# A change to a kernel

A Trainium2 kernel in Tile. Each change is traced through the code before it is run; then its result is given, and at the end why.

## The inputs

From the reference program:

~~~python
D_MODEL = 1024
BATCH = 1
SEQ = 256
DEPTH = 2
D_FF = 2816
DEEPNORM_ALPHA = (2.0 * DEPTH) ** 0.25
DEEPNORM_BETA = (8.0 * DEPTH) ** -0.25
LN_EPS = 1e-5
RMS_EPS = 1e-6
CONV_K = 4
GDN_QK_HEADS = 4
GDN_V_HEADS = 8
GDN_DK = 128
GDN_DV = 128
GDN_CHUNK = 64
GDN_QK_W = GDN_QK_HEADS * GDN_DK
GDN_V_W = GDN_V_HEADS * GDN_DV
GDN_CONV_DIM = 2 * GDN_QK_W + GDN_V_W
SSD_D_INNER = D_MODEL
SSD_HEADDIM = 64
SSD_HEADS = SSD_D_INNER // SSD_HEADDIM
SSD_GROUPS = 2
SSD_STATE = 128
SSD_CHUNK = 128
SSD_CONV_DIM = SSD_D_INNER + 2 * SSD_GROUPS * SSD_STATE
HYB_IN = GDN_CONV_DIM + GDN_V_W + 2 * GDN_V_HEADS + SSD_D_INNER + SSD_CONV_DIM + SSD_HEADS
HYB_OUT = GDN_V_W + SSD_D_INNER
NSA_HEADS = 16
NSA_GROUPS = 2
NSA_DK = 64
NSA_DV = 64
ROPE_DIM = NSA_DK // 4
ROPE_THETA = 500000.0
CMP_LEN = 32
CMP_STRIDE = 16
CMP_HIDDEN = 256
SEL_LEN = 64
SEL_TOPK = 8
SEL_LOCAL = 2
FORCE_SCORE = 1e4
WINDOW = 512
Q_BLOCK = 128
kernel_name = 'hybrid_gdn_ssd_nsa_macaron_deepnorm'
~~~

The reference program's inputs, by name, type and shape:

~~~text
x: float32 [1, 256, 1024]
positions: int32 [1, 256]
ln_g: float32 [2, 3, 1024]
ln_b: float32 [2, 3, 1024]
ffn_w_in: float32 [2, 2, 1024, 5632]
ffn_w_out: float32 [2, 2, 2816, 1024]
hyb_w_in: float32 [1, 1024, 5664]
gdn_conv_w: float32 [1, 4, 2048]
gdn_a_log: float32 [1, 8]
gdn_dt_bias: float32 [1, 8]
gdn_norm_w: float32 [1, 128]
ssd_conv_w: float32 [1, 4, 1536]
ssd_conv_b: float32 [1, 1536]
ssd_a_log: float32 [1, 16]
ssd_dt_bias: float32 [1, 16]
ssd_d: float32 [1, 16]
ssd_norm_w: float32 [1, 1024]
hyb_w_out: float32 [1, 2048, 1024]
nsa_w_in: float32 [1, 1024, 1840]
nsa_cmp_pos: float32 [1, 2, 32, 64]
nsa_cmp_w1: float32 [1, 2, 2048, 256]
nsa_cmp_w2: float32 [1, 2, 256, 64]
nsa_w_out: float32 [1, 1024, 1024]
~~~

## The kernel

This version passes the check below. Parts that the changes do not touch are left out, as marked.

~~~python
import math
from contextlib import ExitStack
import numpy as np
import concourse.bass as bass
import concourse.tile as tile
from concourse import mybir
F32 = mybir.dt.float32
F32R = mybir.dt.float32r
I32 = mybir.dt.int32
AF = mybir.ActivationFunctionType
OP = mybir.AluOpType
AX = mybir.AxisListType.X
AX2 = mybir.AxisListType.XY
PSUM = bass.MemoryType.PSUM
P = 128
T = 256
D = 1024
KD = D // P
DFF = 2816
ALPHA = (2.0 * 2) ** 0.25
LN_EPS = 1e-5
RAW, M4 = 4, 36
CAPS = {
    "raw": (RAW, "SB"), "m4": (M4, "SB"), "x": (2, "SB"),
    "cv": (3, "SB"),
    "dr": (1, bass.MemoryType.DRAM),
    "ps": (2, bass.MemoryType.PSUM), "mp": (2, bass.MemoryType.PSUM), "acc": (4, bass.MemoryType.PSUM),
}
QUOTAS = {"M": None, "S": (8, 8), "Z": (4, 4), "L": (4, 4), "G": (4, 4), "P": (5, 5), "Q": (5, 5), "D": (4, 4), "W": (12, 24), "R": (8, 8)}
KEPT = ("L", "G")
SHARE = {"tensor": 1.0}
NSA_SB = (("acc",), ("acc", "ps"), ("ps",), ("ps",))
FIRST_BASE, FIRST_STEP, FIRST_X = 36, (2, 2), 1024
CATCH = 1
W_HYB, W_NSA = (60.0, 140.0, 25.0, 40.0, 15.0), (50.0, 60.0, 80.0, 10.0)
KEEP_WARM = 5500
PATTERN = ["RRRSRSRR", "RSRRSRR", "RSRRSRR", "RSRRSRR"]
def H3(t, h):
    return t.rearrange("p (h t) -> p h t", h=h)
DEBUG = None
TRACE = None
class Tl:
    def __init__(self, tag, shape, dtype, name, stream, quota, space):
        self.tag, self.shape, self.dtype, self.name = tag, list(shape), dtype, name
        self.stream, self.quota, self.space = stream, quota, space
        self.real = None
        self.acc = []
        self.left = 0
        self.end = 0.0
        self.order = None
        self.slot_free = None
        self.readers = {}
    def view(self):
        n = 1
        for s in self.shape[1:]:
            n *= s
        return V(self, (), 0, self.shape[0], np.arange(n, dtype=np.int32).reshape(self.shape[1:]), self.dtype)
class V:
    def __init__(self, t, chain, p0, p1, ids, dtype):
        self.t, self.chain, self.p0, self.p1, self.ids, self.dtype = t, chain, p0, p1, ids, dtype
    @property
    def shape(self):
        return [self.p1 - self.p0] + list(self.ids.shape)
    def _new(self, step, ids, p0=None, p1=None, dtype=None):
        return V(self.t, self.chain + (step,), self.p0 if p0 is None else p0, self.p1 if p1 is None else p1, ids,
                 dtype or self.dtype)
    def __getitem__(self, key):
        k = key if isinstance(key, tuple) else (key,)
        a, b, st = k[0].indices(self.p1 - self.p0)
        assert st == 1
        return self._new(("get", key), self.ids[k[1:]], self.p0 + a, self.p0 + b)
    def rearrange(self, pat, **sizes):
        def toks(s):
            out, cur = [], None
            for w in s.replace("(", " ( ").replace(")", " ) ").split():
                if w == "(":
                    cur = []
                elif w == ")":
                    out.append(cur)
                    cur = None
                elif cur is None:
                    out.append([w])
                else:
                    cur.append(w)
            return out
        left, right = (toks(s) for s in pat.split("->"))
        assert left[0] == right[0] and len(left[0]) == 1
        dims = {}
        for grp, n in zip(left[1:], self.ids.shape, strict=True):
            known = 1
            free = None
            for w in grp:
                if w in sizes:
                    dims[w] = sizes[w]
                    known *= sizes[w]
                else:
                    assert free is None
                    free = w
            if free is not None:
                dims[free] = n // known
        names = [w for g in left[1:] for w in g]
        x = self.ids.reshape([dims[w] for w in names])
        x = x.transpose([names.index(w) for g in right[1:] for w in g])
        shape = []
        for g in right[1:]:
            n = 1
            for w in g:
                n *= dims[w]
            shape.append(n)
        return self._new(("re", pat, sizes), x.reshape(shape))
    def to_broadcast(self, shape):
        return self._new(("bc", list(shape)), np.broadcast_to(self.ids, shape[1:]))
    def spread(self, n):
        v = self._new(("all", n), self.ids)
        v.n = n
        return v
    def bitcast(self, dt):
        return self._new(("bit", dt), self.ids, dtype=dt)
# ... lines 119 to 135 left out
class Plan:
    SEM = 150.0
    LAT = {"tensor": dict(tensor=0.0, vector=197.0, scalar=197.0, gpsimd=224.0, sync=250.0),
# ... lines 139 to 141 left out
    LATE = 84.0
    SWITCH = 1300.0
    def __init__(self):
        self.ops = []
        self.tiles = []
        self.base = 0
        self.gate = None
        for e in ("tensor", "vector", "scalar", "gpsimd", "sync"):
            setattr(self, e, _Eng(self, e))
    def tile(self, tag, shape, dtype, name, stream="", quota=None, space="SB"):
        t = Tl(tag, shape, dtype, name, stream, quota, space)
        self.tiles.append(t)
        return t.view()
# ... lines 155 to 203 left out
    def price(self, op, eng, fn, args, kw):
        def n(a):
            return a.ids.size
        ps = lambda a: isinstance(a, V) and a.t.space == bass.MemoryType.PSUM
        if eng == "tensor":
# ... lines 209 to 211 left out
            N, M = r.ids.size, l.ids.size
# ... lines 213 to 221 left out
        N = n(args[0]) if isinstance(args[0], V) else n(args[1])
        if isinstance(args[1] if len(args) > 1 else None, V):
            N = max(N, n(args[1]))
# ... lines 225 to 250 left out
    def latency(self, op, eng, to):
        late = eng == "tensor" and not op.quad and op.args[1].dtype != F32R and op.args[2].ids.size <= P
        return self.LAT[eng][to] + (self.LATE if late and to != "tensor" else 0.0)
    @staticmethod
    def quadrant(op):
        l, r = op.args[1:3]
        return l.p1 - l.p0 <= 64 or (op.fn != "transpose" and l.dtype != F32R and l.ids.size <= 64)
    @staticmethod
    def port(eng, fn, args):
        if eng == "gpsimd":
            return fn in ("tensor_tensor", "tensor_copy") and args[-1] is not OP.pow
        if eng != "vector":
            return False
        sb = [isinstance(a, V) and a.t.space == "SB" for a in args]
        if fn == "tensor_tensor":
            return sb[1] and sb[2]
        if fn == "scalar_tensor_tensor":
            return sb[1] and sb[3]
        return fn in ("tensor_copy", "tensor_scalar") and sb[0] and sb[1]
    TURN = 150.0
    TABLES = {"Exp": "exp", "Silu": "silu", "Sin": "silu"}
# ... lines 272 to 312 left out
        def pending_before(tag, stream, idx):
            for k, q in queues.items():
                if k[0] == tag and k[1] != stream and k[1] not in KEPT and heads[k] < len(q) and q[heads[k]].order < idx:
                    return True
            return False
        def release_ready(op):
            for e in [op.eng] + [a[0] for a in (op.alts or [])]:
                ready[e].append(op)
# ... lines 321 to 346 left out
        def try_tag(tag):
            n = -1
            while n != len(granted):
                n = len(granted)
                for k in queues:
                    if k[0] == tag:
                        try_alloc(k)
        def deps_done(op):
            for t in list(op.alloc or []):
                if t.slot_free is not None:
                    op.alloc.remove(t)
                    op.ready = max(op.ready, t.slot_free)
            if op.alloc:
                for t in op.alloc:
                    blocked[(t.tag, t.stream)].setdefault(id(t), []).append(op)
                for tag in {t.tag for t in op.alloc}:
                    try_tag(tag)
            else:
                release_ready(op)
# ... lines 366 to 434 left out
                    if l.dtype == F32R and run:
                        c += 28.0 if run > 1 else 13.0
                    run = 0
                tick = int(st / 3413.3)
                if tick < 4 and activity.get(tick - 1, 0) < 3060:
                    c *= 2
                cols = r.ids.size * (1 if fn == "matmul" and l.dtype == F32R else 4) * (l.p1 - l.p0) / 128
                activity[tick] = activity.get(tick, 0) + cols
                recent.append((st, cols))
                if len(recent) > 400:
                    del recent[:200]
            if e == "scalar" and op.table:
                table = op.table
            if self.port(eng, fn, args):
                port = st + c
            op.start = st
            if fn == "dma_start":
                dma_free = max(dma_free, st + 1300) + op.nbytes / 360.0
                op.end = dma_free + 600
                free[e] = st + c
            else:
                op.end = st + c
                free[e] = st + c
            order.append((eng, fn, args, kw))
            op.fn, op.eng = fn, eng
            left -= 1
            for s in op.succ:
                lat = 400.0 if fn == "dma_start" else self.latency(op, eng, s.eng)
                s.ready = max(s.ready, op.end + lat)
                s.ndep -= 1
                if s.ndep == 0:
                    deps_done(s)
            for t in op.banks:
                t.readers[eng] = op.end
            for t in op.tiles:
                t.left -= 1
                t.end = max(t.end, op.end + self.SEM)
                if t.left == 0:
                    free_slots[t.tag].append(t.end)
                    live[(t.tag, t.stream)] -= 1
                    try_tag(t.tag)
        self.span = max(op.end for op in ops)
        return order
    table_pen = 400
    turn_pen = 1000000
    def emit(self, tc, pools, order):
        nc = tc.nc
        count = 0
        with tc.manual_schedule():
            for eng, fn, args, kw in order:
                def res(a):
                    nonlocal count
                    if not isinstance(a, V):
                        return a
                    t = a.t
                    if t.real is None:
                        pool, bufs = pools[t.tag]
                        count += 1
                        t.real = pool.tile(t.shape, t.dtype, name=f"{t.name}_{count}", tag=t.tag)
                    return a.real()
                r = getattr(getattr(nc, eng), fn)(*[res(a) for a in args], **{k: res(a) for k, a in kw.items()})
                if DEBUG is not None:
                    DEBUG(r, eng, fn, args)
class _Eng:
    def __init__(self, plan, name):
        self._plan, self._name = plan, name
    def __getattr__(self, fn):
        return lambda *args, **kw: self._plan.add(self._name, fn, args, kw)
class _Gate:
    def __init__(self, plan, idx):
        self.plan, self.idx = plan, idx
    def __enter__(self):
        self.plan.gate = self.idx
    def __exit__(self, *a):
        self.plan.gate = None
class K:
    NT = 2
    LAG = 5
    HOME = ("raw", "raw")
    RSTREAM = "R"
    BY_DMA = ("T1", "T2", "T3", "T4")
    def __init__(self, plan, ins, caps):
        self.nc = self.plan = plan
        self.i = ins
        self.caps = caps
        self.consts()
    def one(self, shape, name, dtype=F32, bufs=1):
        tag = "c_" + name
        self.caps.setdefault(tag, (bufs, "SB"))
        return self.plan.tile(tag, shape, dtype, name, stream="")
    def sm(self, shape, name, bufs=1, dtype=F32):
        n = 1
        for s in shape[1:]:
            n *= s
        if self.arena is None or self.arena[1] + n > 1024:
            self.arena = [self.m4(1024, "arena"), 0]
        t, o = self.arena
        self.arena[1] += n
        v = t[:shape[0], o:o + n]
        if dtype != F32:
            v = v.bitcast(dtype)
        if len(shape) > 2:
            names = "abcdef"[:len(shape) - 1]
            v = v.rearrange(f"p ({' '.join(names)}) -> p {' '.join(names)}", **dict(zip(names, shape[1:])))
        return v
    def m4(self, n, name, stream="M", dtype=F32):
        quota = QUOTAS[stream]
        return self.plan.tile("m4", [P, 1024], dtype, name, stream=stream, quota=quota)[:, :n]
    def pair(self, name):
        t = self.plan.tile("cv", [P, 2 * T], F32, name)
        return t[:, :T], t[:, T:]
    def bank(self, tag):
        return self.plan.tile(tag, [P, 512], F32, tag, space=bass.MemoryType.PSUM)
    def consts(self):
        nc = self.nc
        self.ones = self.one([P, P], "ones")
        nc.gpsimd.memset(self.ones, 1.0)
        def sel(name, op, cm, cj):
            m = self.one([P, P], name)
            nc.gpsimd.affine_select(m, self.ones, pattern=[[cj, P]], compare_op=op, fill=0.0, base=0,
                                    channel_multiplier=cm)
            return m
        self.zeros = self.one([P, P], "zeros")
        nc.gpsimd.memset(self.zeros, 0.0)
        self.ident = sel("ident", OP.is_equal, 1, -1)
        self.m_le = sel("m_le", OP.is_ge, -1, 1)
        self.m_lt = sel("m_lt", OP.is_gt, -1, 1)
        self.m_gt = sel("m_gt", OP.is_gt, 1, -1)
        self.mhalf = self.one([P, 1], "mhalf")
        nc.vector.memset(self.mhalf, -0.5)
    def copy(self, out, in_):
        self.plan.add("scalar", "activation", (out, in_, AF.Copy), {}, alts=[("vector", "tensor_copy", (out, in_), {})])
    def zero(self, t):
        n = int(t.ids.size) // P
        if len(t.shape) == 3:
            t = t.rearrange("p a b -> p (a b)")
        self.nc.sync.dma_start(H3(t, n), self.zeros[:, None, :].to_broadcast([P, n, P]))
    def split(self, hi, lo, src):
        self.copy(hi, src)
        self.nc.vector.tensor_tensor(lo, src, hi.bitcast(F32), OP.subtract)
    def unit(self, srcs, parts):
        raw = self.plan.tile("raw", [P, 2048], F32, "raw", stream="W")
        for dst, src in srcs:
            self.nc.sync.dma_start(dst(raw), src)
        out = []
        for f in parts:
            v = f(raw)
            n = int(v.ids.size)
            shape = v.shape
            hi = self.m4(n, "whi", "W", F32R)
            lo = self.m4(n, "wlo", "W", F32R)
            if len(shape) == 3:
                hi, lo = (t.rearrange("p (a b) -> p a b", a=shape[1]) for t in (hi, lo))
            self.split(hi, lo, v)
            out.append((hi, lo))
        return out
    def unit_cols(self, w, c0, n):
        v3 = lambda r: r[:, :KD * n].rearrange("p (k n) -> p k n", k=KD)
        parts = [lambda r, e=e: v3(r)[:, :, e * P:(e + 1) * P] for e in range(n // P)]
        return self.unit([(v3, w[:, :, c0:c0 + n])], parts)
    def unit_rows(self, w, k0, nk, c0, n):
        v3 = lambda r: r[:, :nk * n].rearrange("p (k n) -> p k n", k=nk)
        g = min(nk, 1024 // n)
        out = self.unit([(v3, w[:, k0:k0 + nk, c0:c0 + n])],
                        [lambda r, e=e: v3(r)[:, e:e + g, :] for e in range(0, nk, g)])
        return [(hi[:, k, :], lo[:, k, :]) for hi, lo in out for k in range(g)]
    def tok_weights(self, w, c0, n):
        nk = 2048 // n
        out = []
        for k0 in range(0, KD, nk):
            out += self.unit_rows(w, k0, min(nk, KD), c0, n)
        return out
    def pair_weights(self, w, c0, c1, n):
        out = []
        for k0 in range(0, KD, 4):
            raw = self.plan.tile("raw", [P, 2048], F32, "raw", stream="W")
            step = FIRST_STEP[k0 // 4] if self.first else 4
            self.first = self.first and k0 == 0
            for e in range(0, 4, step):
                for g, c in enumerate((c0, c1)):
# ... lines 615 to 623 left out
    def mm3(self, out, a, b, start, stop, **kw):
        (ah, al), (bh, bl) = a, b
        mm = self.nc.tensor.matmul
        mm(out, ah, bh, start=start, stop=False, **kw)
        mm(out, ah, bl, start=False, stop=False, **kw)
        mm(out, al, bh, start=False, stop=stop, **kw)
    def new_x(self, name="x"):
        t = self.plan.tile("x", [P, KD, 2, 2, P], F32R, "x", stream="")
        return [t[:, :, 0], t[:, :, 1], t]
# ... lines 633 to 646 left out
    def xk(self, x, k):
        return tuple(x[e][:, k].rearrange("p b t -> p (b t)") for e in range(2))
    def xb(self, x, b, k):
        return x[0][:, k, b, :], x[1][:, k, b, :]
    def proj_two(self, x, ws, tags):
        out = [self.bank(tag) for tag in tags]
        mm = self.nc.tensor.matmul
        for ps, w in zip(out, ws):
            for k in range(KD):
                mm(ps, w[0][:, k, :], x[2][:, k].rearrange("p h b t -> p (h b t)"), start=k == 0, stop=False)
        for ps, w in zip(out, ws):
            for k in range(KD):
                mm(ps[:, :T], w[1][:, k, :], self.xk(x, k)[0], start=False, stop=k == KD - 1)
        return out
    def add_two(self, out, ps):
        self.nc.scalar.activation(out, ps[:, T:], AF.Copy)
        self.nc.vector.tensor_tensor(out, ps[:, :T], out, OP.add)
    def two_steps(self, x, w, ps):
        mm = self.nc.tensor.matmul
        for k in range(KD):
            mm(ps, w[0][:, k, :], x[2][:, k].rearrange("p h b t -> p (h b t)"), start=k == 0, stop=False)
            yield
        for k in range(KD):
            mm(ps[:, :T], w[1][:, k, :], self.xk(x, k)[0], start=False, stop=k == KD - 1)
            yield
    def proj_steps(self, x, w, ps):
        for k in range(KD):
            self.mm3(ps, (w[0][:, k, :], w[1][:, k, :]), self.xk(x, k), k == 0, k == KD - 1)
            yield
# ... lines 676 to 696 left out
    def proj_tok(self, x, b, w, ps):
        for _ in self.proj_tok_steps(x, b, w, ps):
            pass
    def proj_tok_steps(self, x, b, w, ps):
        mm = self.nc.tensor.matmul
        for k in range(KD):
            xh, xl = self.xb(x, b, k)
            mm(ps, xh, w[k][0], start=k == 0, stop=False)
            mm(ps, xl, w[k][0], start=False, stop=False)
            yield
        for k in range(KD):
            mm(ps, self.xb(x, b, k)[0], w[k][1], start=False, stop=k == KD - 1)
            if k % 2:
                yield
    def late(self):
        return _Gate(self.plan, self.mark)
    def ln_params(self, l, j):
        g = self.m4(D, "lng", "W")
        bb = self.m4(D, "lnb", "W")
        for t, n in ((g, 'ln_g'), (bb, 'ln_b')):
            self.nc.sync.dma_start(t, self.i[n][l, j:j + 1, :].partition_broadcast(P).rearrange("p a d -> p (a d)"))
        return g, bb
# ... lines 719 to 740 left out
    def scale_h(self, b):
        for c in range(2):
            s = slice(c * 512, (c + 1) * 512)
            self.nc.scalar.activation(self.ah[b][:, s], self.ah[b][:, s], AF.Copy, scale=ALPHA)
    def out_terms(self, acc, terms, first, last, then):
        n = len(terms)
        def go(b, f, c):
            st, w = terms[f]
            cs = slice(c * 512, (c + 1) * 512)
            self.mm3(acc[b][c], st(b), (w[0][:, cs], w[1][:, cs]), first and f == 0, last and f == n - 1)
        cut = max(0, n - self.LAG) if last else n
        for f in range(cut):
# ... lines 753 to 761 left out
    def sums_of_tokens(self, x):
        nc, t = self.nc, x[2]
        a = [self.m4(1024, "xf") for n in range(2)]
        part = lambda v, n: v[:, n * 512:(n + 1) * 512].rearrange("p (k t) -> p k t", k=4)
        a12, a11, a22, a21 = part(a[0], 0), part(a[0], 1), part(a[1], 0), part(a[1], 1)
        for v, b, k in ((a21, 1, 0), (a22, 1, 4), (a11, 0, 0), (a12, 0, 4)):
            self.tt(v, t[:, k:k + 4, 0, b, :].bitcast(F32), t[:, k:k + 4, 1, b, :].bitcast(F32), OP.add)
        self.tt(a22, a21, a22, OP.subtract)
        self.tt(a21, a11, a21, OP.subtract)
        self.tt(a11, a11, a22, OP.subtract)
        self.tt(a12, a12, a11, OP.subtract)
        hi, lo = ([self.m4(1024, n, dtype=F32R) for _ in range(2)] for n in ("sgh", "sgl"))
        for n in (1, 0):
            self.split(hi[n], lo[n], a[n])
        out = {}
        for name, n, c in (("5", 1, 0), ("7", 1, 1), ("2", 0, 1), ("3", 0, 0)):
            out[name] = [(part(hi[n], c)[:, k, :], part(lo[n], c)[:, k, :]) for k in range(4)]
        for b in range(2):
            for c in range(2):
                out["a%d%d" % (b + 1, c + 1)] = [self.xb(x, b, 4 * c + k) for k in range(4)]
        return out
    def block(self, st, w, c0, c1):
        nc, V = self.nc, self.nc.vector
        part = {}
        for h in range(2):
            for r in range(2):
                pair = None
                if self.HOME[r] == "raw":
                    pair = self.plan.tile("raw", [P, 2048], F32, "raw", stream="W")
# ... lines 791 to 795 left out
        A, B, C, D = (self.bank(tag) for tag in ("ps", "ps", "mp", "mp"))
        e1, e2 = self.m4(1024, "e1"), self.m4(1024, "e2")
        lh, rh = slice(0, 512), slice(512, 1024)
        def form(n, h):
            left, right = part["b11", h], part["b12", h]
            to, more = {"T1": (left, right), "T3": (right, part["b22", h]), "T2": (left, part["b22", h]),
                        "T4": (left, part["b21", h])}.get(n, (None, None))
            if to is not None:
                if n in self.BY_DMA:
                    nc.gpsimd.dma_start(to, more, accum_op=OP.add)
                else:
                    V.tensor_tensor(to, to, more, OP.add)
            src = part.get((n, h), right if n == "T3" else left)
            hi, lo = self.m4(1024, "whi", "W", F32R), self.m4(1024, "wlo", "W", F32R)
            self.split(hi, lo, src)
            return hi, lo
        def product(bank, a, n, start, stop):
            for h in range(2):
                hi, lo = form(n, h)
                for k in range(2):
                    cs = slice(k * 512, (k + 1) * 512)
                    self.mm3(bank, st[a][2 * h + k], (hi[:, cs], lo[:, cs]), start and h + k == 0, stop and h + k == 2,
                             **({} if start else {"skip_group_check": True}))
        product(A, "a11", "b11", True, True)
        product(B, "5", "T1", True, True)
        self.copy(e1[:, lh], A)
        product(A, "a12", "b21", False, True)
        self.copy(e1[:, rh], B)
        product(C, "7", "T3", True, True)
        nc.scalar.activation(e2[:, lh], A, AF.Silu)
        V.tensor_tensor(e1[:, rh], e1[:, rh], C, OP.subtract)
        product(B, "3", "b22", False, True)
        product(D, "2", "T2", True, True)
        V.tensor_tensor(e1[:, lh], D, e1[:, lh], OP.subtract)
        product(C, "a22", "T4", False, True)
        yield
        V.tensor_tensor(e2[:, rh], B, e1[:, lh], OP.add)
        V.tensor_tensor(e2[:, lh], e2[:, lh], e2[:, rh], OP.mult)
        V.tensor_tensor(e1[:, rh], e1[:, rh], e1[:, lh], OP.add)
        V.tensor_tensor(e1[:, lh], C, e1[:, lh], OP.subtract)
        nc.scalar.activation(e1[:, lh], e1[:, lh], AF.Silu)
        V.tensor_tensor(e1[:, lh], e1[:, lh], e1[:, rh], OP.mult)
        g = [self.m4(1024, "g", "G", F32R).rearrange("p (f t) -> p f t", f=4) for _ in range(2)]
        for b, src in enumerate((e2, e1)):
            pt = self.bank("mp")
            for f in range(4):
                nc.tensor.transpose(pt[:, f * P:(f + 1) * P], src[:, f * P:(f + 1) * P], self.ident)
            self.split(*(t[:, :, b * P:(b + 1) * P] for t in g), pt.rearrange("p (f t) -> p f t", f=4))
        yield [(g[0][:, f, :], g[1][:, f, :]) for f in range(4)]
    def accs(self):
        return [[self.bank("acc") for c in range(2)] for b in range(2)]
    def ffn(self, l, j, x, then):
        nc = self.nc
        w_in = self.i['ffn_w_in'][l, j].rearrange("(k p) n -> p k n", p=P)
        w_out = self.i['ffn_w_out'][l, j].rearrange("(k p) n -> p k n", p=P)
        acc = self.accs()
        NF = DFF // P
        NT = 1 if self.first else self.NT
        pairs = {}
        def gtiles(f):
            if f // 2 not in pairs:
                pairs[f // 2] = self.m4(1024, "g", "G", F32R).rearrange("p (a t) -> p a t", a=4)
            v = pairs[f // 2]
            return v[:, f % 2 * 2, :], v[:, f % 2 * 2 + 1, :]
        def out_mm(b, f, g, wo, cols=range(2)):
            for c in cols:
                cs = slice(c * 512, (c + 1) * 512)
                bs = slice(b * P, (b + 1) * P)
                self.mm3(acc[b][c], (g[0][:, bs], g[1][:, bs]), (wo[0][:, cs], wo[1][:, cs]), f == 0, f == NF - 1)
        steps = []
        for s in range(NT):
            steps.append(self.pair_weights(w_in, s * 256, DFF + s * 256, 256))
        gts = {}
        both = None
        if NT == 1:
            both = [self.bank("ps") for b in range(2)]
            for k0 in range(0, KD, 2):
                for lo in range(2):
                    for b in range(2):
                        for k in range(k0, k0 + 2):
                            xh, xl = self.xb(x, b, k)
                            if lo:
                                nc.tensor.matmul(both[b], xh, steps[0][k][1], start=False, stop=k == KD - 1)
                            else:
                                nc.tensor.matmul(both[b], xh, steps[0][k][0], start=k == 0, stop=False)
                                nc.tensor.matmul(both[b], xl, steps[0][k][0], start=False, stop=False)
        for b in range(2):
            for s in range(NT):
                if both:
                    ps = both[b]
                else:
                    ps = self.bank("ps")
                    self.proj_tok(x, b, steps[s], ps)
                sg = self.pair("sg")[0]
                nc.scalar.activation(sg, ps[:, :256], AF.Silu)
                nc.vector.tensor_tensor(sg, ps[:, 256:], sg, OP.mult)
                pt = self.bank("mp")
                for e in range(2):
                    nc.tensor.transpose(pt[:, e * P:(e + 1) * P], sg[:, e * P:(e + 1) * P], self.ident)
                for e in range(2):
                    if b == 0:
                        gts[2 * s + e] = gtiles(2 * s + e)
                    gh, gl = gts[2 * s + e]
                    self.split(gh[:, b * P:(b + 1) * P], gl[:, b * P:(b + 1) * P], pt[:, e * P:(e + 1) * P])
            self.scale_h(b)
        todo = []
        late = []
        def flush(keep):
            while len(todo) > keep:
                f, g, wo = todo.pop(0)
                out_mm(0, f, g, wo)
                if f >= NF - self.LAG:
                    late.append((f, g, wo))
                else:
                    out_mm(1, f, g, wo)
        st = None
        s = NT
        self.count = getattr(self, "count", -1) + 1
        for n, kind in enumerate(PATTERN[self.count]):
            if n == 3:
                self.mark = len(self.plan.ops) - 1
            if kind == "S":
                if st is None:
                    st = self.sums_of_tokens(x)
                go = self.block(st, w_in, s * 256, DFF + s * 256)
                next(go)
                wo = self.unit_rows(w_out, 2 * s, 2, 0, D) + self.unit_rows(w_out, 2 * s + 2, 2, 0, D)
                flush(0)
                todo += [(2 * s + f, g, wo[f]) for f, g in enumerate(next(go))]
                s += 2
                continue
            wg = self.unit_cols(w_in, s * 256, 256)
            wu = self.unit_cols(w_in, DFF + s * 256, 256)
            if s == NT:
                for m in range(NT):
                    wo = self.unit_rows(w_out, 2 * m, 2, 0, D)
                    todo += [(2 * m + e, gts[2 * m + e], wo[e]) for e in range(2)]
            banks = self.proj_two(x, (wg[0], wu[0], wg[1], wu[1]), ("ps", "ps", "mp", "mp"))
            wo = self.unit_rows(w_out, 2 * s, 2, 0, D)
            for e in range(2):
                f = 2 * s + e
                sg, up = self.pair("sg")
                self.add_two(sg, banks[2 * e])
                nc.scalar.activation(sg, sg, AF.Silu)
                self.add_two(up, banks[2 * e + 1])
                nc.vector.tensor_tensor(sg, sg, up, OP.mult)
                g = gtiles(f)
                self.split(g[0], g[1], sg)
                flush(1 - e)
                if e:
                    todo.append((f - 1, hold, wo[0]))
                    todo.append((f, g, wo[1]))
                hold = g
            s += 1
        flush(0)
        then(0, acc)
        for c in range(2):
            for f, g, wo in late:
                out_mm(1, f, g, wo, [c])
        then(1, acc)
    def row(self, n, name, srcs):
        t = self.sm([P, n], name)
        o = 0
        for s in srcs:
            m = s.shape[-1]
            with self.late():
                self.nc.sync.dma_start(t[:, o:o + m], s.partition_broadcast(P).rearrange("p a d -> p (a d)"))
            o += m
        return t
    def level_masks(self):
        nc = self.nc
        lm = self.sm([P, 2, 32], "lm")
        for lev in (4, 5):
            n = 1 << lev
            nb = 32 // n
            for c in range(2):
                v = lm[c * 64:(c + 1) * 64, lev - 4, :].rearrange("p (j i) -> p j i", i=n)
                o = self.ones[c * 64:(c + 1) * 64, :32].rearrange("p (j i) -> p j i", i=n)
                nc.gpsimd.affine_select(v, o, pattern=[[-2 * n, nb], [0, n]], compare_op=OP.is_ge, fill=0.0,
                                        base=-n, channel_multiplier=1)
                nc.gpsimd.affine_select(v, v, pattern=[[2 * n, nb], [0, n]], compare_op=OP.is_ge, fill=0.0,
                                        base=2 * n - 1, channel_multiplier=-1)
        hm = self.sm([P, 2], "hm")
        nc.vector.tensor_reduce(hm, self.ident.rearrange("p (q a c) -> p a q c", a=2, c=16), AX2, OP.add)
        return lm, hm
    def conv_tile(self, ps, cw, off, n, c, bias, dst):
        nc = self.nc
        w = lambda k: cw[:, off + k * n + c:off + k * n + c + 1]
        cv, src = self.pair("cv")
        if ps.ids.size > T:
            self.add_two(src, ps)
        else:
            nc.scalar.activation(src, ps, AF.Copy)
        if bias is None:
            nc.scalar.activation(cv, src, AF.Copy, scale=w(3))
        else:
            nc.scalar.activation(cv, src, AF.Identity, scale=w(3), bias=bias)
        for d in (1, 2, 3):
            nc.vector.scalar_tensor_tensor(cv[:, d:], src[:, :T - d], w(3 - d), cv[:, d:], OP.mult, OP.add)
        nc.scalar.activation(dst, cv, AF.Silu)
    def sigmoid(self, dst, src):
        V = self.nc.vector
        V.tensor_scalar(dst, src, -1.0, 87.0, OP.mult, OP.min)
        self.nc.scalar.activation(dst, dst, AF.Exp)
        V.tensor_scalar(dst, dst, 1.0, None, OP.add)
        V.reciprocal(dst, dst)
    def decays(self, cum, r0, cs, dst):
        nc = self.nc
        nc.sync.dma_start(dst.rearrange("p h t -> p (h t)"), cum[r0:r0 + 8, :].spread(P))
        for q in range(2):
            for h in range(q * 4, q * 4 + 4):
                nc.scalar.activation(dst[:, h, :], dst[:, h, :], AF.Relu, scale=-1.0, bias=cs[:, h:h + 1])
            d = dst[:, q * 4:q * 4 + 4, :]
            nc.scalar.activation(d, d, AF.Exp, scale=-1.0)
    def z_gate(self, x, w_in, c0, zs):
        ws = [self.tok_weights(w_in, c0 + c * 512, 512) for c in range(2)]
        for b in range(2):
            for c in range(2):
                ps = self.bank("ps")
                self.proj_tok(x, b, ws[c], ps)
                self.nc.scalar.activation(zs[b][:, c * 512:(c + 1) * 512], ps, AF.Silu)
    def z_gate_steps(self, x, w_in, c0, zs, gated):
        for c in range(2):
            w = self.tok_weights(w_in, c0 + c * 512, 512)
            for b in range(2):
                ps = self.bank("ps")
                for k in range(KD):
                    self.mm3(ps, self.xb(x, b, k), w[k], k == 0, k == KD - 1)
                    yield
                z = zs[b][:, c * 512:(c + 1) * 512]
                self.nc.scalar.activation(z, ps, AF.Copy)
                self.nc.scalar.activation(z, z, AF.Silu)
            gated.append(c)
    def hybrid(self, x, then):
        self.arena = None
        nc, i = self.nc, self.i
        V = nc.vector
        w_in = i['hyb_w_in'][0].rearrange("(k p) n -> p k n", p=P)
        w_out = i['hyb_w_out'][0].rearrange("(k p) n -> p k n", p=P)
        lm, hm = self.level_masks()
        two = lambda t: t.rearrange("p (h r) -> p h r", r=2)
# ... lines 1037 to 1105 left out
        E = self.sm([P, 3, 2, 24], "E")
# ... lines 1107 to 1112 left out
        cum = self.plan.tile("dr", [48, P], F32, "cum", space=bass.MemoryType.DRAM)
# ... lines 1114 to 1116 left out
        def gdn_conv(dests, banks=("ps", "ps")):
            for n in range(0, len(dests), 2):
                w = self.unit_cols(w_in, dests[n][0] * P, 256)
                for e in range(2):
                    c, dst = dests[n + e]
                    ps = self.bank(banks[e])
                    wide = c < 8
                    if not wide:
                        ps = ps[:, :T]
                    yield from (self.two_steps if wide else self.proj_steps)(x, w[e], ps)
                    self.conv_tile(ps, cw, 0, 16, c, None, dst)
# ... lines 1128 to 1159 left out
        def delta():
            for b in range(2):
                tb = slice(b * P, (b + 1) * P)
                DT = H3(self.m4(1024, f"DT{b}"), 8)
# ... lines 1164 to 1172 left out
                AT = H3(self.m4(1024, f"AT{b}"), 8)
# ... lines 1174 to 1179 left out
            QS = [slice(32 * Q, 32 * Q + 32) for Q in range(4)]
# ... lines 1181 to 1205 left out
            for b, d in enumerate(blk):
                Y = H3(self.m4(1024, f"Y{b}"), 8)
                self.zero(Y)
                XT = self.m4(1024, f"XT{b}")
# ... lines 1210 to 1223 left out
            def spread(q, b):
                with _Gate(self.plan, len(self.plan.ops) - 1):
                    gs[q, b] = H3(self.m4(1024, "G", "D"), 8)
                    self.decays(cum, b * 24 + 8 + q * 8, cs[:, b, 8 + q * 8:16 + q * 8], gs[q, b])
            CP = [slice(0, 64), slice(64, 128)]
# ... lines 1229 to 1269 left out
            def lower(b, h):
                d = blk[b]
                nc.tensor.matmul(pT[b][64:128, h * 64:(h + 1) * 64], d['AT'][0:64, h, 64:128], d['X'][0:64, h, :],
                                 start=True, stop=True)
            def upper(b, h):
                d = blk[b]
                nc.tensor.matmul(pY[b][0:64, h * 64:(h + 1) * 64], d['T'][64:128, h, :], d['Y'][64:128, h, 64:128],
                                 start=True, stop=True)
            def shift(b):
                self.copy(blk[b]['T'][64:128], H3(pT[b], 8)[64:128])
            def reduce(b):
                y = blk[b]['Y'][0:64, :, 64:128]
                V.tensor_tensor(y, y, H3(pY[b], 8)[0:64], OP.subtract)
# ... lines 1283 to 1306 left out
            S = None
            neg = self.sm([P, 8], "neg")
            V.tensor_scalar(neg, eg[:, 1, 0:8], -1.0, None, OP.mult)
            for b, d in enumerate(blk):
# ... lines 1311 to 1333 left out
                if b == 0:
                    S = H3(self.m4(1024, "S"), 8)
# ... lines 1336 to 1416 left out
        def gate():
            yield from self.z_gate_steps(x, w_in, 3088, zs, gated)
        def space2():
# ... lines 1420 to 1422 left out
            for q in range(2):
# ... lines 1424 to 1429 left out
                for b in range(2):
# ... lines 1431 to 1447 left out
                    G = gs[q, b]
# ... lines 1449 to 1478 left out
        def out_a():
# ... lines 1480 to 1482 left out
            for s in range(4):
                wo = self.unit_rows(w_out, 2 * s, 2, 0, D)
                for e in range(2):
                    for b in range(2):
                        for c in range(2):
                            cs = slice(c * 512, (c + 1) * 512)
                            self.mm3(acc[b][c], self.xb(oT[0], b, 2 * s + e), (wo[e][0][:, cs], wo[e][1][:, cs]),
                                     s + e == 0, False)
                        yield
        self.weave(list(zip((delta(), space(), gate(), space2(), out_a()), W_HYB)))
        terms = []
        for s in range(4):
            wo = self.unit_rows(w_out, 8 + 2 * s, 2, 0, D)
            terms += [((lambda b, k=2 * s + e: self.xb(oT[1], b, k)), wo[e]) for e in range(2)]
        self.out_terms(acc, terms, False, True, lambda b: then(b, acc))
    def rope_tables(self):
# ... lines 1499 to 1517 left out
        M = 1.5 * 2.0 ** 23
# ... lines 1519 to 1535 left out
    def tt(self, out, a, b, op):
        self.plan.add("gpsimd", "tensor_tensor", (out, a, b, op), {}, alts=[("vector", "tensor_tensor", (out, a, b, op), {})])
    def rope(self, x, b, heads):
        c, s = (t[:, b, None, :].to_broadcast([P, heads, 8]) for t in self.cs)
        x1, x2 = x[:, :, 0:8], x[:, :, 8:16]
        tmp = self.sm([P, 4, 8, 8], "rtmp", bufs=2)
        a, d, e, f = (tmp[:, n, :heads, :] for n in range(4))
        self.tt(a, x1, c, OP.mult)
        self.tt(d, x2, s, OP.mult)
        self.tt(e, x2, c, OP.mult)
        self.tt(f, x1, s, OP.mult)
        self.tt(x1, a, d, OP.subtract)
        self.tt(x2, e, f, OP.add)
    def nsa(self, x, then):
        self.arena = None
        nc, i = self.nc, self.i
        V = nc.vector
        w_in = i['nsa_w_in'][0].rearrange("(k p) n -> p k n", p=P)
        BIG = 2.0 ** 100
# ... lines 1555 to 1567 left out
        def chunk(r):
            out = []
            for k0, nk in ((0, 6), (6, 2)):
                v3 = lambda t, nk=nk: t[:, :nk * 280].rearrange("p (k n) -> p k n", k=nk)
                ks = slice(k0, k0 + nk)
                parts = self.unit([(lambda t, v3=v3: v3(t)[:, :, 0:256], w_in[:, ks, 1280 + r * 256:1536 + r * 256]),
                                   (lambda t, v3=v3: v3(t)[:, :, 256:280], w_in[:, ks, 1792 + r * 24:1816 + r * 24])],
                                  [lambda t, v3=v3, e=e: v3(t)[:, e:min(e + 3, nk), :] for e in range(0, nk, 3)])
                out += [(hi[:, k, :], lo[:, k, :]) for hi, lo in parts for k in range(hi.shape[1])]
            return out
# ... lines 1578 to 1581 left out
        def kv(b):
            for r in range(2):
                ps = self.bank("ps")
                yield from self.proj_tok_steps(x, b, ws[r], ps[:, :280])
                nc.scalar.activation(ktok[:, b, r, :, 0, :], H3(ps[:, :128], 2), AF.Copy)
                self.copy(vtok[:, b, r, :], ps[:, 128:256])
                self.copy(gat[:, b, r * 24:(r + 1) * 24], ps[:, 256:280])
# ... lines 1589 to 1601 left out
        def blk(name, w):
            m = self.sm([P, P // w], name)
            nc.gpsimd.affine_select(m, self.ones[:, :P // w], pattern=[[-w, P // w]], compare_op=OP.is_ge, fill=0.0,
                                    base=0, channel_multiplier=1)
            nc.gpsimd.affine_select(m, m, pattern=[[w, P // w]], compare_op=OP.is_ge, fill=0.0,
                                    base=w - 1, channel_multiplier=-1)
            return m
# ... lines 1609 to 1640 left out
        def keys(b):
            self.rope(ktok[:, b, :, :, 0, :].rearrange("p r g d -> p (r g) d"), b, 4)
            nc.gpsimd.tensor_copy(ktok[:, b, :, :, 1, :], ktok[:, b, :, :, 0, :])
            pt = self.bank("mp")
            for r in range(2):
                for g in range(2):
                    o = (g * 2 + r) * P
                    nc.tensor.transpose(pt[:, o:o + P], ktok[:, b, r, g].rearrange("p c d -> p (c d)"), self.ident)
            tb = slice(b * P, (b + 1) * P)
            self.split(kd[0][:, :, :, tb], kd[1][:, :, :, tb], pt.rearrange("p (g r t) -> p g r t", g=2, r=2))
        wq = self.tok_weights(w_in, 0, 512)
        done = set()
        def wait(*what):
            while not done.issuperset(what):
                yield 'wait'
        def dense():
            for b in range(2):
                yield from kv(b)
                if b == 1:
                    yield from compress_in()
                yield from queries(0, wq, [b])
                keys(b)
                self.sigmoid(gat[:, b], gat[:, b])
                done.add(("k", b))
                self.scale_h(b)
                yield
            yield from queries(1, self.tok_weights(w_in, 512, 512), range(2))
        kcb = self.sm([P, 2, 2, 16], "kcb")
        vbd = self.m4(1024, "vbd").rearrange("p (g n d) -> p g n d", g=2, n=8)
        F = self.m4(1024, "F").rearrange("p (v g t) -> p v g t", v=2, g=2)
        X = self.m4(1024, "X").rearrange("p (v k g c) -> p v k g c", v=2, k=16, g=2)
# ... lines 1672 to 1765 left out
        HALF = [slice(0, 64), slice(64, 128)]
        SB, turn = NSA_SB, [0]
        def attend(g, b):
            N = (b + 1) * P
            per = 2 - b
            gv = gat[:, b, :].rearrange("p (h two r) -> p two r h", two=2, r=3)
            PT = {}
            for half in range(2):
                sc = self.sm([P, 2, 2, 4], "asum", bufs=4)
                tiles = []
                for h0 in range(0, 4, per):
                    ps = self.bank(SB[2 * g + b][turn[0] % len(SB[2 * g + b])])
                    turn[0] += 1
                    s4 = ps.rearrange("p (h r t) -> p h r t", h=per, r=2)
                    first = True
                    if b == 0:
                        nc.tensor.matmul(ps, idr, mr.rearrange("p a t -> p (a t)"), start=True, stop=False)
                        first = False
                    for n in range(per):
                        h = 2 * (h0 + n) + half
                        for c in range(2):
                            last = b == 0 and n == per - 1 and c == 1
                            nc.tensor.matmul(s4[:, n], qs[b][g][:, h, :], kd[c][:, g, :, :N], start=first, stop=last)
                            first = False
                    if b == 1:
                        nc.tensor.matmul(s4[:, 0, :, P:], idr, mr[:, :2, :], start=False, stop=True)
# ... lines 1792 to 1830 left out
            po = self.bank(("acc", "mp")[g])
            first = True
            for r in range(2):
                for kb in range(b + 1):
                    yield
                    for half in range(2):
                        nc.tensor.matmul(po[HALF[half]], vtok[:, kb, r, g * 64:(g + 1) * 64], PT[half, r, kb],
                                         start=first, stop=False)
                    first = False
            yield from wait(("c", b))
            yield
# ... lines 1842 to 1845 left out
        def attention():
            for g in range(2):
                for b in range(2):
                    yield from wait(("k", b), ("q", g, b))
                    yield from attend(g, b)
                    done.add(("o", g, b))
        def compressed():
            yield from compress()
            for b in range(2):
                yield from wait(("q", 0, b), ("q", 1, b))
                yield from cmp_probs(b)
        w_out = i['nsa_w_out'][0].rearrange("(k p) n -> p k n", p=P)
        acc = []
        def term(t):
            parts = self.unit_rows(w_out, 2 * t, 2, 0, D)
            return [((lambda b, k=2 * t + e: self.xb(oT, b, k)), parts[e]) for e in range(2)]
        def outs():
# ... lines 1863 to 1877 left out
    def run(self, stages):
        nc = self.nc
        self.ah = [None, None]
        self.first = True
        x = self.new_x()
        warm = self.bank("acc")
        def spin(*heads):
            for n in heads:
                nc.tensor.matmul(warm[:, :n * P], self.ones, self.ones[:, None, :].to_broadcast([P, n, P]),
                                 start=True, stop=True)
# ... lines 1888 to 1905 left out
            def then(b, acc, s, state=state, last=last, l=l, idx=idx):
                if b == 0:
                    state['x'] = None if last else self.new_x()
                    state['gb'] = self.ln_params(l, idx)
                self.layer_norm(b, acc, s, state['gb'], state['x'], last)
# ... lines 1911 to 1925 left out
SPLIT, SHIFT = 4900, 10
HOMES = [38, 1389, 3572, 4905, 6238, 7367]
ORDER = {
# ... lines 1929 to 1982 left out
def group(n):
    return (n + SHIFT * (n >= SPLIT)) // 6
STAGES = [('ffn', 0, 0, 0), ('hyb', 0, 0, 1), ('ffn', 0, 1, 2), ('ffn', 1, 0, 0), ('nsa', 1, 0, 1), ('ffn', 1, 1, 2)]
def program(tc, ctx, ins, stages):
    caps = dict(CAPS)
    plan = Plan()
    K(plan, ins, caps).run(stages)
    order = plan.order({k: n for k, (n, _) in caps.items()})
    pools = {}
    for tag, (n, space) in caps.items():
        kw = dict(space=dict(PSUM=PSUM, DRAM=bass.MemoryType.DRAM)[space]) if space != "SB" else {}
        pools[tag] = (ctx.enter_context(tc.tile_pool(name="t_" + tag, bufs=n, **kw)), n)
    plan.emit(tc, pools, order)
    return plan
_INS = ['x', 'positions', 'ln_g', 'ln_b', 'ffn_w_in', 'ffn_w_out', 'hyb_w_in', 'gdn_conv_w', 'gdn_a_log',
        'gdn_dt_bias', 'gdn_norm_w', 'ssd_conv_w', 'ssd_conv_b', 'ssd_a_log', 'ssd_dt_bias', 'ssd_d',
        'ssd_norm_w', 'hyb_w_out', 'nsa_w_in', 'nsa_cmp_pos', 'nsa_cmp_w1', 'nsa_cmp_w2', 'nsa_w_out']
def kernel(**inputs):
# ... lines 2001 to 2004 left out
    for name in _INS:
# ... lines 2006 to 2009 left out
        ins[name] = nc.dram_tensor(f"in_{name}_dram", a.shape, mybir.dt.from_np(a.dtype), kind="ExternalInput").ap()
    ins['out'] = nc.dram_tensor("out_0_dram", (1, T, D), F32, kind="ExternalOutput").ap()
# ... lines 2012 to 2016 left out
~~~

## The check

Each version is built for the chip and then run in the instruction-level simulator with its race detector on. The run must end, and the outputs must be finite and agree with the reference within bounds. A version can fail by a data race, a semaphore race, a deadlock, NaN or inf, wrong values, a read of memory that it has not written, or a refusal by the build. The simulator fills memory that was never written with NaN and refuses most reads of bytes that still belong to an earlier tile. Tile gives a tile its slot at its first write; tiles of one tag take their slots in the order in which the code first writes them, while other ready work may be reordered; a deadlock over slots is found when the kernel is built.

## Change 1, to the kernel above

~~~diff
--- before.py
+++ after.py
@@ -34,7 +34,7 @@
 CATCH = 1
 W_HYB, W_NSA = (60.0, 140.0, 25.0, 40.0, 15.0), (50.0, 60.0, 80.0, 10.0)
 KEEP_WARM = 5500
-PATTERN = ["RRRSRSRR", "RSRRSRR", "RSRRSRR", "RSRRSRR"]
+PATTERN = ["RRRSRSRR", "SRSRRS", "SRSRRS", "SRSRRS"]
 def H3(t, h):
     return t.rearrange("p (h t) -> p h t", h=h)
 DEBUG = None
@@ -512,7 +512,7 @@
     LAG = 5
     HOME = ("raw", "raw")
     RSTREAM = "R"
-    BY_DMA = ("T1", "T2", "T3", "T4")
+    BY_DMA = ("T1", "T2", "T3")
     def __init__(self, plan, ins, caps):
         self.nc = self.plan = plan
         self.i = ins
~~~

### Trace

1. The hunks, in order.
 - `PATTERN`: entry 0 stays `"RRRSRSRR"`. Entries 1 to 3 go from `"RSRRSRR"` to `"SRSRRS"`. This touches the loop in `ffn`, `s`, `todo`, `late`, `gts`, the `acc` banks, and the "raw" and "m4" tags.
 - `BY_DMA`: "T4" leaves the tuple, so `form("T4", h)` takes its `else` branch. This touches the "raw" parts `left` and `part["b21", h]`.

2. Do the letters still cover the width? `NF = DFF // P` is 22, so there are 11 pairs of tiles. In the first call `NT = 1`, and six R plus two S give 6 + 4 = 10, total 11. In later calls `NT = 2`. The old string gave 5 + 4 = 9. The new one gives 3 + 6 = 9, total 11. No column of `w_in` is passed over or run beyond: the last S has s = 9, columns 2304 to 2815. The count closes.

3. Do `self.mark` and `hold` survive? `n == 3` occurs in a six-letter string, so the mark is set. `hold` is set in e = 0 before `todo.append((f - 1, hold, wo[0]))` in e = 1 of the same R. Both close.

4. Do the first `NT` pairs still reach the output product? Their gates are built before the loop, into `gts[0..3]`. They enter `todo` in one place, inside the R path: `if s == NT:` then `todo += [(2 * m + e, gts[2 * m + e], wo[e]) for e in range(2)]`. The S path ends in `continue` above that line.

5. By hand for call 1 (`self.count` = 1, NT = 2, s = 2):
 - n = 0, S: `block` at s = 2; `flush(0)` finds `todo` empty; tiles f = 4..7 are appended; s becomes 4.
 - n = 1, R: s = 4, so `s == NT` is false; f = 8, 9 are appended during the step; s becomes 5.
 - n = 2, S: f = 10..13; s = 7.
 - n = 3 and 4, R: f = 14, 15, then 16, 17; s = 9.
 - n = 5, S: f = 18..21; s = 11.
 At no R is s equal to 2. The final `flush(0)` drains f = 18..21 only. Tiles f = 0..3 are never passed to `out_mm`.
 The old string began with R at s = 2, so the condition held there. In call 0 it still holds at s = 1.

6. What follows in the accumulators? `out_mm` passes `f == 0` as the `start` of `mm3`. With f = 0 absent, no matmul into the four "acc" banks of that call has `start=True`. The first is f = 4 with `start=False`. By the Trainium skill's PSUM page, such a matmul adds where the written bit is set and overwrites where it is clear, and nothing but a TensorE instruction changes the bits. The "acc" tag has four slots, used by earlier stages, whose last groups wrote all 512 columns in `out_terms` or `out_mm` style products. Where those bits remain set, f = 4 is added to a finite leftover sum. If they were clear, it would overwrite, and four of 22 tiles would still be missing. Both readings give a wrong sum.

7. Could this be stopped earlier than the comparison? `product` passes `skip_group_check` when it reopens a bank, so some group check exists; `out_mm` passes none. Whether it refuses an unopened group, or whether the addition counts as a read of an earlier tile's bytes, is not shown in the printed lines. These stay possible, not certain.

8. Is the T4 branch sound? `V.tensor_tensor(to, to, more, OP.add)` takes `left` and `part["b21", h]`. With `HOME = ("raw", "raw")` these are fp32 SBUF tiles on 128 partitions, legal for VectorE. `product(A, "a12", "b21", ...)` only reads b21 earlier through `split`, so its bytes are intact. T4 follows T2 on the same `left`, and Tile tracks that write and read. The values match what the accumulating DMA made. The lines that load the parts are left out, and this branch changes none of them.

9. Are there slots for three S letters? The four "raw" parts per block fit `RAW` = 4, since the block's last `form` comes before its first `yield` and the `wo` loads come after. `st` lives across more letters, with m4 at 36. The slot scheduling in `try_alloc` is left out, so no deadlock can be claimed.

10. Ranking. The loss of f = 0..3 in three of four feed-forward calls, with the missing `start`, is certain on every schedule. A refusal over the unopened group or the leftover bytes is possible first. The T4 move is sound. The forecast is a run whose finite outputs disagree with the reference.

Verdict before the run: it gives wrong values (chance of passing: 3 in 100).

### Result

The version read memory that it had not written, or went out of bounds.

~~~text
RuntimeError: Attempt to read data for psum tensor acc_783_4849 (id: 187) accessed memory that's potentially conflicting with
  - acc_595_3851 (line 493, 
~~~

## Trying a fix

Steps 4 to 6 found this: an opening S skips tiles 0 to 3. The message, cut after "line 493,", names acc_783_4849 as read over bytes of acc_595_3851, as step 7 thought possible. The S path must queue those tiles before its existing `flush(0)`.

~~~diff
--- before.py
+++ after.py
@@ -920,4 +920,8 @@
                 go = self.block(st, w_in, s * 256, DFF + s * 256)
                 next(go)
+                if s == NT:
+                    for m in range(NT):
+                        wo = self.unit_rows(w_out, 2 * m, 2, 0, D)
+                        todo += [(2 * m + e, gts[2 * m + e], wo[e]) for e in range(2)]
                 wo = self.unit_rows(w_out, 2 * s, 2, 0, D) + self.unit_rows(w_out, 2 * s + 2, 2, 0, D)
                 flush(0)
~~~

In calls 1 to 3, `flush(0)` now issues f = 0 with `start=True` into all four "acc" banks, then f = 1 to 3, before f = 4. Call 0 still uses the R path. Sixteen "W" tiles of weights are now requested around that flush, within the 24 of the quota, and two old plus two new "G" tiles make four. A slot deadlock or the tighter numerics of three S blocks remain the risks, but passing is likelier. Chance of passing: 72 in 100.

The patched version passed the check.

The run confirms that the queued tiles remove the refused read and that the outputs agree within bounds; the patched version was not run on a chip. The patch cures the fault and keeps both parts of the change. It repeats the R path's queueing lines, which call 0 still needs. The forecast's "within the 24 of the quota" guessed at left-out lines: `QUOTAS` prints `(12, 24)`, but `try_alloc`, which likely reads it, is left out.

## Why change 1 failed

The deciding rule comes from the check's text: most reads of bytes that still belong to an earlier tile are refused, and a matmul with `start=False` adds to such bytes where their written bits are still set, which takes a read. Before the change every string began with R at `s == NT`, so f = 0 was issued with `start=True`.

A chip would be harmed (not run): the code omits four of 22 tiles, and the Trainium skill's PSUM page says such a group adds wherever the bit is set.

The trace in hindsight. Steps 4 to 6 reached the cause, and step 7 named the refusal as possible; the ranking failed in step 10, which put wrong values first. That took the run to reach a comparison. The check's own text says the simulator refuses most reads of bytes that still belong to an earlier tile. `accs` takes four new "acc" tiles in each call from four slots, and `start=False` asks to add onto them. Together these put the refusal likely at the first f = 4 matmul, before any output could be compared.

The recounts in steps 2 and 5 hold. Step 8's acceptance of the T4 move is consistent with the patched version, which keeps it and passes.

To carry over. When a pattern string changes which branch runs first, find the work that only one branch queues, and check that the matmul with `start=True` is still issued. If it is not, an accumulation into a reused PSUM slot adds to the earlier tile's bytes where their written bits are still set, and the simulator refuses that read before values are compared. Where the bits are clear the product overwrites, and the skipped work is still missing from the sum.
